# A change to a kernel

A Trainium2 kernel in Tile. Each change is traced through the code before it is run; then its result is given, and at the end why.

## The inputs

From the reference program:

~~~python
D_MODEL = 1024
BATCH = 1
SEQ = 512
DEPTH = 2
DEC_BATCH = 8
DEC_SEQ = 4
PAST_LEN = 4096
PAGE_SIZE = 128
N_MIXERS = 2
N_LRU_LAYERS = (DEPTH + 1) // 2
N_SG_LAYERS = DEPTH // 2
D_RNN = 3 * D_MODEL // 2
N_LRU_HEADS = 16
LRU_BLOCK = D_RNN // N_LRU_HEADS
CONV_W = 4
LRU_C = 8.0
CHUNK = 128
D_SG = 3 * D_MODEL // 2
N_SG_GROUPS = 16
SG_GROUP = D_SG // N_SG_GROUPS
D_FF = 4 * D_MODEL
EPS = 1e-6
kernel_name = "hawk_gmlp_interleaved_decoder_step"
_drawn_inputs = setup_inputs
def setup_inputs(seed: int = 0) -> dict:
    key = jax.random.key(seed)
    ks = iter(jax.random.split(key, 40))
    f32 = jnp.float32
    def nrm(shape, s):
        return jax.random.normal(next(ks), shape, f32) * s
    D = D_MODEL
    NL, NC, H, BS, G = N_LRU_LAYERS, N_SG_LAYERS, N_LRU_HEADS, LRU_BLOCK, N_SG_GROUPS
    a0 = jax.random.uniform(next(ks), (NL, D_RNN), f32, 0.9, 0.999)
    p = a0 ** (1.0 / LRU_C)
    return {
        "x_prompt": nrm((BATCH, SEQ, D), 1.0),
        "x_sample": nrm((DEC_BATCH, DEC_SEQ, D), 1.0),
        "c_prompt": nrm((BATCH, D), 1.0),
        "c_sample": nrm((DEC_BATCH, D), 1.0),
        "state_lru_h": nrm((NL, DEC_BATCH, D_RNN), 0.5),
        "state_lru_conv": nrm((NL, DEC_BATCH, CONV_W - 1, D_RNN), 1.0),
        "ada_w": nrm((DEPTH, D, 6 * D), 0.5 * D ** -0.5),
        "ada_b": nrm((DEPTH, 6 * D), 0.02),
        "norm_g": 1.0 + nrm((DEPTH, 4, D), 0.05),
        "lru_w_in": nrm((NL, D, 2 * D_RNN), D ** -0.5),
        "lru_conv_w": nrm((NL, CONV_W, D_RNN), CONV_W ** -0.5),
        "lru_conv_b": nrm((NL, D_RNN), 0.02),
        "lru_wa": nrm((NL, H, BS, BS), BS ** -0.5),
        "lru_ba": nrm((NL, H, BS), 0.02),
        "lru_wx": nrm((NL, H, BS, BS), BS ** -0.5),
        "lru_bx": nrm((NL, H, BS), 0.02),
        "lru_lambda": jnp.log(p) - jnp.log1p(-p),
        "lru_w_out": nrm((NL, D_RNN, D), D_RNN ** -0.5),
        "sg_w_in": nrm((NC, D, 2 * D_SG), D ** -0.5),
        "sg_b_in": nrm((NC, 2 * D_SG), 0.02),
        "sg_ln_g": 1.0 + nrm((NC, D_SG), 0.05),
        "sg_ln_b": nrm((NC, D_SG), 0.02),
        "sg_ws": nrm((NC, G, CHUNK, CHUNK), CHUNK ** -0.5),
        "sg_bs": 1.0 + nrm((NC, G, CHUNK), 0.1),
        "sg_w_out": nrm((NC, D_SG, D), D_SG ** -0.5),
        "mlp_w_up": nrm((DEPTH, D, D_FF), D ** -0.5),
        "mlp_w_down": nrm((DEPTH, D_FF, D), D_FF ** -0.5),
    }
def setup_inputs(seed=0):
    import zlib
    import numpy as np
    out = dict(_drawn_inputs(seed))
    spreads = {}
    factors = {'lru_ba': 8.0, 'lru_bx': 7.392, 'sg_b_in': 2.737, 'sg_ln_b': 2.839}
    for name, (base, spread) in spreads.items():
        noise = np.random.default_rng([zlib.crc32(name.encode()), seed]).standard_normal(out[name].shape)
        drawn = base * np.exp(spread * noise) if base else spread * noise
        out[name] = __import__('jax').numpy.asarray(drawn.astype(out[name].dtype))
    for name, factor in factors.items():
        out[name] = (out[name] * factor).astype(out[name].dtype)
    return out
~~~

## The kernel

This version passes the check below. Parts that the changes do not touch are left out, as marked.

~~~python
from contextlib import ExitStack
import concourse.bass as bass
import concourse.tile as tile
from concourse import mybir
from concourse.masks import make_identity
from concourse._compat import with_exitstack
F32 = mybir.dt.float32
F32R = mybir.dt.float32r
I32 = mybir.dt.int32
AF = mybir.ActivationFunctionType
ALU = mybir.AluOpType
PSUM = bass.MemoryType.PSUM
P = 128
D = 1024
KD = D // P
SEQ = 512
# ... lines 17 to 19 left out
T = SEQ + NSMP
HW = T // 2
HS = (slice(0, HW), slice(HW, T))
# ... lines 23 to 28 left out
XBW = 3 + SEQ + NS * 7
# ... lines 30 to 34 left out
PAIRS = ((0, 0), (0, 1), (1, 0), (1, 1), (1, 2), (2, 1), (2, 2))
def f32(ap):
    return ap.bitcast(F32)
class Clock:
    def __init__(self):
        self.now, self.tasks, self.forced = 0.0, [], 0
    def add(self, gen, delay=0):
        t = [self.now + delay, gen]
        self.tasks.append(t)
        return t
    def step(self, t):
        d = next(t[1], None)
        if d is None:
            t[1] = None
            self.tasks.remove(t)
        else:
            t[0] = self.now + d
    def tick(self, n=1):
        self.now += n
        for t in list(self.tasks):
            while t[1] is not None and t[0] <= self.now:
                self.step(t)
    def drain(self, *ts):
        self.forced += 1
        for t in ts:
            while t[1] is not None:
                self.step(t)
        self.forced -= 1
@with_exitstack
def trunk_kernel(
# ... lines 65 to 67 left out
    sg_w_in, sg_b_in, sg_ln_g, sg_ln_b, sg_ws, sg_bs, sg_w_out, mlp_w_up, mlp_w_down,
    y_prompt, y_sample, h_prompt, conv_prompt, h_sample, conv_sample, v_sample,
):
    nc = tc.nc
    V = nc.vector
    A = nc.scalar
    uid = [0]
    def nm(s):
        uid[0] += 1
        return f"{s}_{uid[0]}"
    const = ctx.enter_context(tc.tile_pool(name="const", bufs=1))
    wpool = ctx.enter_context(tc.tile_pool(name="wpool", bufs=16))
    accp = ctx.enter_context(tc.tile_pool(name="accp", bufs=3, space=PSUM))
    auxp = ctx.enter_context(tc.tile_pool(name="auxp", bufs=2, space=PSUM))
    gpool = ctx.enter_context(tc.tile_pool(name="gpool", bufs=26))
    bpool = ctx.enter_context(tc.tile_pool(name="bpool", bufs=2))
    def slot(name, dt=F32):
        return gpool.tile([P, SLOT], dt, tag="s", name=nm(name))
    def acc():
        return accp.tile([P, 2, 512], F32, tag="acc", name=nm("acc"))
    def aux():
        return auxp.tile([P, 512], F32, tag="aux", name=nm("aux"))
# ... lines 90 to 97 stand in the diff
    ones = const.tile([P, 32], F32, name="ones")
    V.memset(ones, 1.0 / 32)
    dmean = const.tile([P, P], F32, name="dmean")
    V.memset(dmean, 1.0 / D)
    sel4 = const.tile([P, 32], F32, name="sel4")
    V.tensor_tensor(sel4, ident[:, 0:32], ident[:, 32:64], op=ALU.add)
    V.tensor_tensor(sel4, sel4, ident[:, 64:96], op=ALU.add)
    V.tensor_tensor(sel4, sel4, ident[:, 96:128], op=ALU.add)
    epsc = const.tile([P, 1], F32, name="epsc")
    V.memset(epsc, EPS)
    warm = const.tile([P, 1], F32, name="warm")
    X = const.tile([P, KD, T], F32, name="X")
    HH = const.tile([P, KD, T], F32R, name="HH")
    HL = const.tile([P, KD, T], F32R, name="HL")
    HSM = const.tile([P, KD, NSMP], F32, name="HSM")
    MIX = const.tile([P, KD, T], F32, name="MIX")
    R = const.tile([P, T], F32, name="R")
    MOD = [const.tile([P, NMOD, KD, 9], F32, name=f"MOD{l}") for l in range(2)]
    AM = [[MOD[l][:, i] for i in (1, 2, 4, 5)] for l in range(2)]
    VEC = const.tile([P, KR, V_N], F32, name="VEC")
    wv_in, wv_out = lru_w_in[0], lru_w_out[0]
    class Unit:
        spare = False
        def __init__(self, pos, src, kn, cols):
            self.pos, self.src, self.kn, self.cols = pos, src, kn, cols
            kb = min(kn, 1024 // cols)
            while kn % kb:
                kb -= 1
            self.kb, self.n = kb, kb * cols
            self.npc = (kn // kb) * -(-self.n // 512)
            self.done, self.views, self.gen, self.raws = 0, [], None, []
        def dma(self, upto=None):
            for k0 in range(len(self.raws) * self.kb, self.kn if upto is None else upto, self.kb):
                raw = wtile("raw")
                nc.sync.dma_start(raw[:, 0:self.n].rearrange("p (k n) -> p k n", k=self.kb),
                                  self.src[k0 * P:(k0 + self.kb) * P, :].rearrange("(k p) n -> p k n", p=P))
                self.raws.append(raw)
        def pieces(self):
            for raw in self.raws:
                if not self.spare:
                    hi, lo = wtile("hi", F32R), wtile("lo", F32R)
                for c in range(0, self.n, 512):
# ... lines 140 to 144 left out
                    for k in range(0, st, self.cols):
                        self.views.append((h_[:, k:k + self.cols], l_[:, k:k + self.cols]))
                    A.copy(h_, raw[:, c:c + st])
                    V.tensor_tensor(l_, raw[:, c:c + st], f32(h_), op=ALU.subtract)
                    yield
        def piece(self):
            if self.gen is None:
                self.gen = self.pieces()
            next(self.gen)
            self.done += 1
            return self.done == self.npc
        def lhs(self, j):
            return [(hi[:, j * P:(j + 1) * P], lo[:, j * P:(j + 1) * P]) for hi, lo in self.views]
# ... lines 158 to 160 left out
    class Gates(Unit):
        def __init__(self, pos, w, s):
            self.pos, self.w, self.s = pos, w, s
            self.kb, self.cols, self.n, self.npc = 7, P, 7 * P, 2
            self.done, self.views, self.gen = 0, [], None
        def dma(self):
            raw = wtile("graw")
            nc.gpsimd.memset(raw[:, 0:7 * P], 0.0)
            for j in range(4):
                for kt in range(3):
                    r0, r1_ = max(96 * j, 128 * kt), min(96 * j + 96, 128 * kt + 128)
                    if r0 >= r1_:
                        continue
                    c = KT_PB[kt] * P + 96 * j - KT_M0[kt] * P
                    nc.sync.dma_start(raw[r0 - 128 * kt:r1_ - 128 * kt, c:c + 96],
                                      self.w[0, 4 * self.s + j, r0 - 96 * j:r1_ - 96 * j, :])
            self.raws = [raw]
    class Stream:
        LD, LS = 180, 80
        def __init__(self):
            self.us, self.ix, self.nd, self.ns = [], {}, 0, 0
        def put(self, key, u):
            self.ix[key] = len(self.us)
            self.us.append(u)
        def dma_to(self, i):
            while self.nd <= i:
                self.us[self.nd].dma()
                self.nd += 1
        def split_to(self, i):
            while self.ns <= i:
# ... lines 191 to 201 left out
        def dma_task(self):
            while self.nd < len(self.us):
                w = self.us[self.nd].pos - self.LD - clk.now
# ... lines 205 to 208 left out
        def split_task(self):
            while self.ns < len(self.us):
                u = self.us[self.ns]
                w = u.pos - self.LS + u.done * (self.LS - 12) / u.npc - clk.now
# ... lines 213 to 219 left out
    pos = [0]
    def plan():
        def block(name, w, k0, kn, c0, cols, at, ticks):
            st.put(name, Unit(at, w[k0 * P:(k0 + kn) * P, c0:c0 + cols], kn, cols))
# ... lines 224 to 228 left out
        def gates(s, at):
            for i, w in enumerate((lru_wa, lru_wx)):
# ... lines 231 to 259 left out
        p = mlp_plan(0, p + 288)
        wi, wo = sg_w_in[0], sg_w_out[0]
        for c in range(3):
            block(("su", c), wi, 0, KD, c * 256, 256, p + 48 * c, 0)
        p += 288
        for c in range(6):
            p = block(("sv", c), wi, 0, KD, DR + c * 256, 256, p, 96)
        for c in range(3, 6):
            p = block(("su", c), wi, 0, KD, c * 256, 256, p, 96)
        for c in range(2):
            p = block(("so", c), wo, 0, 6, c * 512, 512, p, 144)
        for c in range(2):
            block(("f", 1, c), wo, 6, 6, c * 512, 512, p + 72 * c, 0)
        mlp_plan(1, p + 288)
    plan()
    def mm3(ps, lhs, rhs, halves, ks=None, col=None):
        n = len(lhs)
        ks = range(n) if ks is None else ks
        for i in ks:
            for a, b in ((0, 0), (0, 1), (1, 0)):
                for h in halves:
# ... lines 281 to 316 stand in the diff
                nc.tensor.matmul(self.ps[:, 0:HW], dmean, p[:, 0:HW], start=True, stop=True)
                return
            n = SEQ - HW
            for j, c0, c1 in ((0, 0, P), (1, 0, P), (1, P, n)):
                nc.tensor.matmul(self.ps[0:c1 - c0, j:j + 1], p[:, c0:c1], dmean[:, 0:1], start=True, stop=True)
            for g in range(4):
                nc.tensor.matmul(self.ps[32 * g:32 * g + 32, 2:3], p[:, n:HW], dmean[:, 0:1], start=True, stop=True,
                                 tile_position=(0, 32 * g))
        def wait(self):
            while self.task[1] is not None:
                if clk.forced:
                    clk.drain(self.task)
                else:
                    yield 2
        def rstd(self, out):
            rstd(out, self.ps[:, 0:HW])
    def rstd(out, ms):
        t_ = slot("rs")[:, 0:HW]
        A.activation(out, ms, AF.Abs_reciprocal_sqrt, bias=epsc)
        A.activation(t_, out, AF.Square)
        V.scalar_tensor_tensor(t_, ms, EPS, t_, op0=ALU.add, op1=ALU.mult)
# ... lines 338 to 340 left out
        V.tensor_tensor(tmp, out, out, op=ALU.mult)
        V.scalar_tensor_tensor(tmp, tmp, -0.5, v, op0=ALU.mult, op1=ALU.mult)
        V.scalar_tensor_tensor(out, tmp, 1.5, out, op0=ALU.add, op1=ALU.mult)
    def smp(ap):
        return ap.rearrange("p k (s t) -> p k s t", t=TS)
    def smp_mod(m):
        n = m.shape[1]
        return m[:, :, 1:9].rearrange("p k (s o) -> p k s o", o=1).to_broadcast([P, n, NS, TS])
    def half_cols(h):
        return (0, HW) if h == 0 else (HW, SEQ)
    def smp_split(k0, k1):
        A.copy(HH[:, k0:k1, SEQ:T], HSM[:, k0:k1])
        V.tensor_tensor(HL[:, k0:k1, SEQ:T], HSM[:, k0:k1], f32(HH[:, k0:k1, SEQ:T]), op=ALU.subtract)
    def smp_scale(Am, k0, k1):
        n = k1 - k0
        w3 = HSM[:, k0:k1]
        V.tensor_tensor(smp(w3), smp(X[:, k0:k1, SEQ:T]), smp_mod(Am[:, k0:k1]), op=ALU.mult)
        V.tensor_tensor(w3, w3, R[:, None, SEQ:T].to_broadcast([P, n, NSMP]), op=ALU.mult)
    def smp_shift(sh, k0, k1):
        V.tensor_tensor(smp(HSM[:, k0:k1]), smp(HSM[:, k0:k1]), smp_mod(sh[:, k0:k1]), op=ALU.add)
    def scale(Am, k, c0, c1):
        wv = MIX[:, k, c0:c1]
        V.scalar_tensor_tensor(wv, X[:, k, c0:c1], Am[:, k, 0:1], R[:, c0:c1], op0=ALU.mult, op1=ALU.mult)
    def shift_split(sh, k, c0, c1):
        wv = MIX[:, k, c0:c1]
        A.activation(HH[:, k, c0:c1], wv, AF.Identity, bias=sh[:, k, 0:1])
        V.scalar_tensor_tensor(HL[:, k, c0:c1], wv, sh[:, k, 0:1], f32(HH[:, k, c0:c1]),
                               op0=ALU.add, op1=ALU.subtract)
    def ada_half_dma(sec, half, ts=None, n=4):
        ts = [] if ts is None else ts
        for k in range(2 * len(ts), 2 * (len(ts) + n), 2):
            t_ = wtile("ada")
            nc.sync.dma_start(t_.rearrange("p (a n) -> p a n", a=2),
                              ada_w[0, k * P:(k + 2) * P, sec * D + half * 512:sec * D + half * 512 + 512]
                              .rearrange("(a p) n -> p a n", p=P))
            ts.append(t_)
        return ts
    crow = wtile("crow")
# ... lines 379 to 381 left out
    r1 = wtile("r1")[0:20, :]
    nc.sync.dma_start(r1[0:8, :], norm_g.rearrange("l j d -> (l j) d"))
    nc.sync.dma_start(r1[8:20, :], ada_b.rearrange("l (j d) -> (l j) d", d=D))
    xsr = wtile("xsr")[0:NSMP, :]
# ... lines 386 to 388 left out
    def x_dma(i):
        xrow.append(wtile("xrow").rearrange("p (i n) -> p i n", i=4))
# ... lines 391 to 402 left out
    def load_vec():
        r2t.extend(wtile("r2") for _ in range(2))
        for i in range(2):
            r2, c0, c1 = r2t[i], i * 768, (i + 1) * 768
            for r, n, src in ((V_ST, 24, state_lru_conv[0].rearrange("s j d -> (s j) d")),
# ... lines 408 to 411 left out
                nc.gpsimd.dma_start(r2[r:r + n, 0:768], src[:, c0:c1])
    def vec_layout():
        for i in range(2):
            px = aux()
            for k in range(6):
                nc.tensor.transpose(px[:, k * V_N:(k + 1) * V_N], r2t[i][0:V_N, k * P:(k + 1) * P],
                                    ident[0:V_N, 0:V_N])
            V.tensor_copy(VEC[:, 6 * i:6 * i + 6, :], px[:, 0:6 * V_N].rearrange("p (k s) -> p k s", s=V_N))
    xfill = slot("fill")[:, 0:512]
    V.memset(xfill, 0.0)
    def fill(n):
        if n:
            psf = aux()
            for _ in range(n):
# ... lines 426 to 428 left out
    def x_layout(k):
        for j in range(2):
            px = aux()
            for i in range(4):
                nc.tensor.transpose(px[:, i * P:(i + 1) * P], xrow[k // 2][:, i, j * P:(j + 1) * P], ident)
            (V.tensor_copy if j else A.copy)(X[:, k + j, 0:SEQ], px)
    def x_sq(k):
        A.activation(MIX[:, k, 0:SEQ], X[:, k, 0:SEQ], AF.Square)
# ... lines 437 to 439 left out
    for i in range(2):
        cth, ci = slot("cth")[0:9, 0:512], cr[:, i * 512:(i + 1) * 512]
        A.activation(cth, ci, AF.Tanh, scale=0.5)
        V.tensor_scalar(cth, cth, 0.5, 0.5, op0=ALU.mult, op1=ALU.add)
        V.tensor_tensor(ci, ci, cth, op=ALU.mult)
    A.activation(warm[0:9], cth[:, 0:1], AF.Abs_reciprocal_sqrt)
    psc = aux()
    for k in range(KD):
        nc.tensor.transpose(psc[:, k * 16:k * 16 + 9], cr[:, k * P:(k + 1) * P], ident[0:9, 0:9])
    V.tensor_copy(scT[:, :, 0:9], psc[:, 0:P].rearrange("p (k s) -> p k s", s=16)[:, :, 0:9])
    def xs_layout():
        px = aux()
        for k in range(KD):
            nc.tensor.transpose(px[:, k * NSMP:(k + 1) * NSMP], xsr[:, k * P:(k + 1) * P], ident[0:NSMP, 0:NSMP])
        V.tensor_copy(X[:, :, SEQ:T], px[:, 0:KD * NSMP].rearrange("p (k s) -> p k s", s=NSMP))
    G1 = const.tile([P, KD, 20], F32, name="G1")
    def g1_layout():
        px = aux()
        for k in range(KD):
            nc.tensor.transpose(px[:, k * 20:(k + 1) * 20], r1[:, k * P:(k + 1) * P], ident[0:20, 0:20])
        V.tensor_copy(G1, px[:, 0:KD * 20].rearrange("p (k s) -> p k s", s=20))
    def ada_add(l, sec, kk, nq, src):
        b = G1[:, kk:kk + nq, 8 + 6 * l + sec:9 + 6 * l + sec]
        V.tensor_tensor(MOD[l][:, sec, kk:kk + nq, :], src, b.to_broadcast([P, nq, 9]), op=ALU.add)
    def ada_derive(l, idx, k0=0, k1=KD):
        g = G1[:, k0:k1, 4 * l + idx:4 * l + idx + 1].to_broadcast([P, k1 - k0, 9])
        am = AM[l][idx][:, k0:k1]
        V.scalar_tensor_tensor(am, am, 1.0 if idx % 2 == 0 else 0.0, g, op0=ALU.add, op1=ALU.mult)
        V.tensor_scalar(am, am, -0.5, None, op0=ALU.mult)
    def ada_mm(ps, ts, ks):
        for k in ks:
            for g in range(4):
                c = (k % 2) * 512 + g * P
                nc.tensor.matmul(ps[32 * g:32 * g + 32, 0:P], scT[:, k, :], ts[k // 2][:, c:c + P],
                                 start=(k == 0), stop=(k == KD - 1), tile_position=(0, 32 * g))
    def ada_half(sec, half, ts, ps=None):
        if ps is None:
# ... lines 477 to 479 left out
        A.copy(raw[:, 0:P], ps[:, 0:P])
        pt = aux()
        nc.tensor.transpose(pt[:, 0:P], raw[:, 0:P], ident)
        ada_add(0, sec, 4 * half, 4, pt[:, 0:P].rearrange("p (g s) -> p g s", g=4)[:, :, 0:9])
    def ada_gen(jobs, every):
        def load(l, blk, k):
            ts_ = [wtile("ada") for _ in range(2)]
# ... lines 487 to 491 left out
        nxt = load(*steps[0])
        yield every
        for i, (l, blk, k) in enumerate(steps):
            ts_, nxt = nxt, load(*steps[i + 1]) if i + 1 < len(steps) else None
            if k == 0:
                ps = aux()
            for g in range(4):
                nc.tensor.matmul(
                    ps[32 * g:32 * g + 32, :], scT[:, k, :], ts_[g // 2][:, (g % 2) * 512:(g % 2) * 512 + 512],
                    start=(k == 0), stop=(k == KD - 1), tile_position=(0, 32 * g))
# ... lines 502 to 505 left out
            A.copy(raw[:, 0:512], ps)
            yield 12
            pt = aux()
            for q in range(4):
                nc.tensor.transpose(pt[:, q * P:(q + 1) * P], raw[:, q * P:(q + 1) * P], ident)
            ptv = pt.rearrange("p (q g s) -> p q g s", q=4, g=4)
            for g in range(4):
                c = blk * 2048 + g * 512
                ada_add(l, c // D, (c % D) // P, 4, ptv[:, :, g, 0:9])
            for idx in ((0,), (1,), (2, 3))[blk]:
                ada_derive(l, idx)
            yield every - 12
    class Chain:
        def __init__(self, l, idx, S, h, nxt):
            self.l, self.idx, self.S, self.h, self.nxt = l, idx, S, h, nxt
            self.k = 0
            self.task = clk.add(self.run())
        def need(self, k):
            clk.forced += 1
            while self.k <= k and self.task[1] is not None:
                clk.step(self.task)
            clk.forced -= 1
        def run(self):
            h, Gm, nxt = self.h, AM[self.l][self.idx], self.nxt
            Rh = R[:, HS[h]]
            c0, c1 = half_cols(h)
            yield from self.S.wait()
            self.S.rstd(Rh)
            yield 14
            if h == 1:
                w = slot("us")
                w3 = w[:, 0:KD * NSMP].rearrange("p (k s) -> p k s", k=KD)
                V.tensor_tensor(w3, MIX[:, :, SEQ:T], R[:, None, SEQ:T].to_broadcast([P, KD, NSMP]), op=ALU.mult)
                V.tensor_tensor(smp(w3), smp(w3), smp_mod(Gm), op=ALU.mult)
                V.tensor_tensor(X[:, :, SEQ:T], X[:, :, SEQ:T], w3, op=ALU.add)
                yield 8
            S2 = None if nxt is None else Stat()
            for k in range(0, KD, 2):
                wv = MIX[:, k:k + 2, c0:c1]
                V.tensor_tensor(wv, wv, R[:, None, c0:c1].to_broadcast([P, 2, c1 - c0]), op=ALU.mult)
                for j in range(k, k + 2):
                    V.scalar_tensor_tensor(X[:, j, c0:c1], MIX[:, j, c0:c1], Gm[:, j, 0:1], X[:, j, c0:c1],
                                           op0=ALU.mult, op1=ALU.add)
                if S2 is not None:
                    S2.add2(X[:, k:k + 2, HS[h]], MIX[:, k:k + 2, HS[h]])
                yield 4
            if nxt is None:
# ... lines 553 to 557 left out
            Am, sh = AM[nxt[0]][nxt[1]], MOD[nxt[0]][:, 3 * (nxt[1] // 2)]
# ... lines 559 to 563 left out
            for k in range(0, KD, 2):
                wv = MIX[:, k:k + 2, c0:c1]
                for j in range(k, k + 2):
                    scale(Am, j, c0, c1)
                    shift_split(sh, j, c0, c1)
                self.k += 2
                yield 40
    def first_sweeps(key, chains, evac):
        for h in range(2):
            for grp in ((0, 1, 2, 3), (4, 5)):
                lhs = [st.get(key(m // 2)).lhs(m % 2) for m in grp]
                ps = [acc() for _ in range(len(grp) // 2)]
                for k in range(KD):
                    chains[h].need(k)
                    for i in range(len(grp)):
                        for a in (0, 1):
                            mm(ps[i // 2][:, i % 2, 0:HW], lhs[i][k][a], HH[:, k, HS[h]], k + a == 0, False)
                for i, m in enumerate(grp):
                    for k in range(KD):
                        mm(ps[i // 2][:, i % 2, 0:HW], lhs[i][k][0], HL[:, k, HS[h]], False, k == KD - 1)
                    if i % 2:
                        for j in range(2):
                            evac(m - 1 + j, ps[i // 2][:, j, 0:HW], h)
    def mix_add(m, ps, first):
        mv = MIX[:, m].rearrange("p (h n) -> p h n", h=2)
        if first:
            A.copy(mv, ps[:, :, 0:HW])
        else:
# ... lines 592 to 598 stand in the diff
            mm3(ps, lhs(m), rhs, (0, 1))
            mix_add(m, ps, False)
            for h in range(2):
                S[h].add(MIX[:, m, HS[h]])
        if rows:
            rows.add(both)
# ... lines 605 to 610 stand in the diff
                        mm3(ps[i // 2], lhs(m), rhs, (h,), ks=ks, col=i % 2)
                        if i % 2 and ks is parts[-1]:
                            mv = MIX[:, m - 1:m + 1, HS[h]]
                            V.tensor_tensor(mv, mv, ps[i // 2][:, :, 0:HW], op=ALU.add)
                            S[h].add2(mv, slot("sq")[:, 0:T].rearrange("p (j n) -> p j n", j=2))
                            if rows and h == 1:
                                rows.add((m - 1, m))
            if rows and h == 1:
                rows.finish(S[1])
            else:
                chains.append(Chain(l, idx, S[h], h, nxt))
        return chains
    class LastRows:
        TT = ((HW, HW + P), (HW + P, SEQ))
        def __init__(self, Gm):
            self.Gm = Gm
            self.rows = [wtile("fr") for _ in self.TT] + [slot("fs")]
        def add(self, ms):
            m = ms[0]
            for j in ms:
# ... lines 631 to 686 stand in the diff
                g = k % 4
                nc.tensor.matmul(pst[32 * g:32 * g + 32, h, 0:HW], ones, MIX[:, k, HS[h]],
                                 start=(k < 4), stop=(k >= 4), tile_position=(0, 32 * g))
    sh0, A0 = MOD[0][:, 0], AM[0][0]
    def hin_scaled(k0, k1):
        ada_derive(0, 0, k0, k1)
        V.tensor_tensor(smp(HSM[:, k0:k1]), smp(X[:, k0:k1, SEQ:T]), smp_mod(A0[:, k0:k1]), op=ALU.mult)
        smp_split(k0, k1)
        for k in range(k0, k1):
            A.activation(HH[:, k, 0:SEQ], X[:, k, 0:SEQ], AF.Identity, scale=A0[:, k, 0:1])
            V.scalar_tensor_tensor(HL[:, k, 0:SEQ], X[:, k, 0:SEQ], A0[:, k, 0:1], f32(HH[:, k, 0:SEQ]),
                                   op0=ALU.mult, op1=ALU.subtract)
    def hin_full(k0, k1):
        w3 = HSM[:, k0:k1]
        V.tensor_tensor(w3, w3, R[:, None, SEQ:T].to_broadcast([P, k1 - k0, NSMP]), op=ALU.mult)
        smp_shift(sh0, k0, k1)
        smp_split(k0, k1)
        for k in range(k0, k1):
            scale(A0, k, 0, SEQ)
            shift_split(sh0, k, 0, SEQ)
    K0, K1 = range(4), range(4, KD)
# ... lines 708 to 723 left out
    V.tensor_tensor(MIX[:, :, SEQ:T], X[:, :, SEQ:T], X[:, :, SEQ:T], op=ALU.mult)
    accs = [acc() for _ in range(3)]
    def g0_mm(m, k):
        hi, lo = (u0, u0, u1)[m].views[k]
        s = slice(P * (m % 2), P * (m % 2) + P)
        for i, (w, r) in enumerate(((hi, HH), (hi, HL), (lo, HH))):
            for h in (0, 1):
                mm(accs[m][:, h, 0:HW], w[:, s], r[:, k, HS[h]], k == 0 and i == 0, k == KD - 1 and i == 2)
# ... lines 732 to 750 left out
    sq = slot("p0")[:, 0:T].rearrange("p (h n) -> p h n", h=2)
    def sums(h):
        pst = aux()
        for k in range(KD):
            g = k % 4
            nc.tensor.matmul(pst[32 * g:32 * g + 32, 0:HW], ones, MIX[:, k, HS[h]],
                             start=(k < 4), stop=(k >= 4), tile_position=(0, 32 * g))
        A.copy(sq[:, h], pst[:, 0:HW])
    def mean_rstd(h):
        pst = aux()
        nc.tensor.matmul(pst[:, 0:HW], dmean, sq[:, h], start=True, stop=True)
        rstd(R[:, HS[h]], pst[:, 0:HW])
    gts, xbs, xcs, xhs, xls, yhs, yls = {}, {}, {}, {}, {}, {}, {}
    ux0 = st.us[st.ix["x", 0, 0]:][:2]
    ux0[0].spare = True
    for m in range(3):
# ... lines 767 to 773 left out
        V.tensor_tensor(gts[m][:, 0:T].rearrange("p (h n) -> p h n", h=2), accs[m][:, :, 0:HW],
                        R.rearrange("p (h n) -> p h n", h=2), op=ALU.mult)
        if m == 0:
            for _ in range(4):
# ... lines 778 to 785 left out
    x0 = [ux0[0].lhs(0), ux0[0].lhs(1), ux0[1].lhs(0)]
    LC = const.tile([P, KR, 4], F32, name="LC")
    def lru_consts():
        lw = slot("lw")
        def lc(i):
            return lw[:, i * KR:(i + 1) * KR]
# ... lines 792 to 797 left out
        V.tensor_tensor(z, z, lam, op=ALU.min)
        yield 1
        V.tensor_scalar(z, z, -87.0, None, op0=ALU.max)
        V.tensor_scalar(kf, z, 1.4426950408889634, 12582912.0, op0=ALU.mult, op1=ALU.add)
# ... lines 802 to 811 left out
        V.tensor_scalar(kf, kf, 127.0, 8388608.0, op0=ALU.add, op1=ALU.mult)
# ... lines 813 to 815 left out
        V.tensor_tensor(w_, pp, f32(lwi), op=ALU.mult)
        yield 2
        V.tensor_scalar(q_, w_, 2.0, None, op0=ALU.add)
        V.reciprocal(q_, q_)
        yield 2
        V.tensor_tensor(q_, q_, w_, op=ALU.mult)
        V.tensor_tensor(q2, q_, q_, op=ALU.mult)
# ... lines 823 to 829 left out
        V.scalar_tensor_tensor(pp, pp, 2.0, q_, op0=ALU.mult, op1=ALU.mult)
        V.tensor_scalar(z, lam, -1.0, 0.0, op0=ALU.mult, op1=ALU.max)
        yield 2
        V.tensor_tensor(pp, pp, z, op=ALU.add)
# ... lines 834 to 838 left out
    def xb_evac(m, ps):
        xb = xbs[m] = slot("xb")
        xs = xb[:, XS0:XBW].rearrange("p (s c) -> p s c", c=7)
        V.memset(xb[:, 0:3], 0.0)
        V.tensor_copy(xs[:, :, 0:3], VEC[:, m, V_ST:V_ST + 24].rearrange("p (s c) -> p s c", c=3))
        n = SEQ - HW
        A.copy(xb[:, 3:3 + HW], ps[:, 0, 0:HW])
        A.copy(xb[:, 3 + HW:XS0], ps[:, 1, 0:n])
        A.copy(xs[:, :, 3:7], ps[:, 1, n:HW].rearrange("p (s c) -> p s c", c=4))
        convs.append(clk.add(conv(m), 4))
    def conv(m):
# ... lines 850 to 861 left out
        xs = xb[:, XS0:XBW].rearrange("p (s c) -> p s c", c=7)
        V.scalar_tensor_tensor(xc[:, SEQ:T].rearrange("p (s c) -> p s c", c=4), xs[:, :, 3:7], w3,
# ... lines 864 to 866 left out
        xhs[m], xls[m] = slot("xh", F32R), slot("xl", F32R)
        A.copy(xhs[m][:, 0:T], xc[:, 0:T])
        yield 6
        V.tensor_tensor(xls[m][:, 0:T], xc[:, 0:T], f32(xhs[m][:, 0:T]), op=ALU.subtract)
        V.tensor_copy(CST[:, m, 0:3], xb[:, SEQ:SEQ + 3])
        V.tensor_copy(CST[:, m, 3:27].rearrange("p (s c) -> p s c", c=3), xs[:, :, 4:7])
    def g_evac(m, ps):
        gts[m] = slot("gt")
        A.activation(gts[m][:, 0:T].rearrange("p (h n) -> p h n", h=2), ps[:, :, 0:HW], AF.Gelu_apprx_tanh)
    def g_copy(m, ps):
        gts[m] = slot("gt")
        A.copy(gts[m][:, 0:T].rearrange("p (h n) -> p h n", h=2), ps[:, :, 0:HW])
    def branch(name, s, evac):
        for i, ms in ((0, (0, 1)), (1, (2,))):
            u = st.get((name, s, i))
            for j, mt in enumerate(ms):
                ps = acc()
                mm3(ps, u.lhs(j), hin_rhs, (0, 1))
                evac(3 * s + mt, ps)
    ths = {}
    def gates(s):
        clk.drain(*convs)
# ... lines 889 to 902 stand in the diff
    def chain(s, with_y=True):
        ms = range(3 * s, 3 * s + 3)
        av, tv = {}, {}
        for m in ms:
            av[m], tv[m] = (MIX[:, m], MIX[:, 3 + m]) if s == 0 else (slot("a"), slot("a2"))
            thr, thi, c2 = ths[0, m], ths[1, m], LC[:, m, 2:3]
            A.activation(av[m][:, 0:T], thr[:, 0:T], AF.Exp, scale=c2, bias=c2)
            A.activation(tv[m][:, 0:T], thr[:, 0:T], AF.Tanh, scale=c2, bias=c2)
            V.scalar_tensor_tensor(thi[:, 0:T], thi[:, 0:T], 1.0, xcs.pop(m)[:, 0:T], op0=ALU.add, op1=ALU.mult)
            yield 10
        for m in ms:
            thr = ths[0, m]
            A.activation(thr[:, 0:T], av[m][:, 0:T], AF.Square)
            V.scalar_tensor_tensor(thr[:, 0:T], thr[:, 0:T], 1.0, tv.pop(m)[:, 0:T], op0=ALU.add, op1=ALU.mult)
            yield 4
        for m in ms:
            thr = ths[0, m]
            A.activation(thr[:, 0:T], thr[:, 0:T], AF.Sqrt, scale=-1.0)
            yield 4
        for m in ms:
            mu, b, a = ths.pop((0, m)), ths.pop((1, m)), av[m]
# ... lines 924 to 940 left out
    def y_split(m, yh, yl):
        g = gts.pop(m)
        yhs[m], yls[m] = yh, yl
        A.copy(yh[:, 0:T], g[:, 0:T])
# ... lines 945 to 950 left out
    def wout(s, cs):
        rhs = [(yhs[m], yls[m]) for m in range(3 * s, 3 * s + 3)]
        for c in cs:
            u = st.get(("w", s, c))
            for j in range(2):
                ps = acc()
                mm3(ps, u.lhs(j), rhs, (0, 1))
                mix_add(2 * c + j, ps, s == 0)
    accs = [acc() for _ in range(3)]
    for m in range(3):
        mm3(accs[m], x0[m], hin_rhs, (0, 1), ks=K0)
# ... lines 962 to 971 left out
    for m in range(3):
        mm3(accs[m], x0[m], hin_rhs, (0, 1), ks=K1)
        xb_evac(m, accs[m])
    t_ada = clk.add(ada_gen([(0, 1), (0, 2)], 85))
    def g0_shift():
        pa = aux()
        for u, c0 in zip(ug0, (0, 256)):
            for k in range(KD):
                g = k % 4
                nc.tensor.matmul(pa[32 * g:32 * g + 32, c0:c0 + u.cols], scP[:, k, :], u.raw_of(k),
                                 start=(k < 4), stop=(k >= 4), tile_position=(0, 32 * g))
        w = slot("gsh")
        A.copy(w[:, 0:384], pa[:, 0:384])
# ... lines 985 to 1000 left out
    clk.drain(t_lc, t_g0)
# ... lines 1002 to 1005 left out
    clk.drain(t_c0)
# ... lines 1007 to 1009 left out
    clk.drain(t_y)
    wout(0, range(4))
    branch("x", 2, xb_evac)
    clk.drain(t_c1, clk.add(y_task(1)))
# ... lines 1014 to 1018 left out
    clk.drain(t_c2)
# ... lines 1020 to 1023 left out
    clk.drain(t_c3, t_ada, t_y)
# ... lines 1025 to 1029 left out
    def singles(ms, n):
        return [((a, b), (range(n),)) for a, b in zip(ms[::2], ms[1::2])]
    def state_out():
        for (src, n, outs) in ((HST, 9, ((0, 1, h_prompt.rearrange("l s d -> (l s) d")),
# ... lines 1034 to 1036 left out
            for b in range(3):
                pt = aux()
                for q in range(4):
                    nc.tensor.transpose(pt[0:n, q * P:(q + 1) * P], src[:, 4 * b + q, :], ident)
                o = slot("st")
                V.tensor_copy(o[0:n, 0:512], pt[0:n, :])
                for lo_, hi_, dst in outs:
                    nc.gpsimd.dma_start(dst[:, b * 512:(b + 1) * 512], o[lo_:hi_, 0:512])
                yield 30
    def final6(i, rhs, groups_a, l, idx, nxt):
        return final_proj(lambda m: st.get(("f", i, m // 4)).lhs(m % 4), rhs, (),
                          (groups_a, singles(range(8), 6)), l, idx, nxt)
    chains = final6(0, rhs, [(range(6), (range(3), range(3, 6))), ((6, 7), (range(6),))], 0, 1, (0, 2))
    def mlp(l, nxt, chains, tasks):
        for q in range(4):
            hh, hl = [None] * 8, [None] * 8
            def evac(m, ps, h=None):
                if hh[m] is None:
                    hl[m] = slot("hl", F32R)
                    hh[m] = slot("hh", F32R)
                w = slot("hf")
                if h is None:
                    dl, dh, dw = [t_[:, 0:T].rearrange("p (h n) -> p h n", h=2) for t_ in (hl[m], hh[m], w)]
                else:
                    dl, dh, dw = hl[m][:, HS[h]], hh[m][:, HS[h]], w[:, HS[h]]
                A.activation(dw, ps, AF.Relu)
                A.activation(dw, dw, AF.Square)
                A.copy(dh, dw)
                V.tensor_tensor(dl, dw, f32(dh), op=ALU.subtract)
            if q == 0:
                first_sweeps(lambda c: ("u", l, 0, c), chains, evac)
                for t in tasks:
                    clk.add(t)
            for c in range(3 if q == 0 else 0, 4):
                u = st.get(("u", l, q, c))
                for j in range(2):
                    ps = acc()
                    mm3(ps, u.lhs(j), hin_rhs, (0, 1))
                    evac(2 * c + j, ps[:, :, 0:HW])
            rhs = list(zip(hh, hl))
            if q == 3:
                return final_proj(lambda m: st.get(("d", l, 3, m // 2)).lhs(m % 2), rhs, (0, 1),
                                  (singles(range(2, 8), 8),) * 2, l, 3, nxt)
            for c in range(4):
                u = st.get(("d", l, q, c))
                for j in range(2):
                    ps = acc()
                    mm3(ps, u.lhs(j), rhs, (0, 1))
                    mix_add(2 * c + j, ps, q == 0)
    sg = {}
    def sg_prepare():
# ... lines 1088 to 1097 left out
        for b in range(2):
            wr = wtile("ws").rearrange("p (g s) -> p g s", g=8)
            nc.sync.dma_start(wr, sg_ws[0, 8 * b:8 * b + 8].rearrange("g t s -> t g s"))
            nc.gpsimd.affine_select(wr, wr, [[0, 8], [-1, P]], ALU.is_ge, 0.0, base=0, channel_multiplier=1)
            wrs.append(wr)
# ... lines 1103 to 1106 left out
        for b in range(2):
            L = wtile("lnl")[0:32, 0:768]
# ... lines 1109 to 1115 left out
            Ls.append(L)
# ... lines 1117 to 1122 left out
        for b in range(4):
            wr = wrs[b // 2]
            if b % 2 == 0:
                V.tensor_reduce(W1[:, 4 * b:4 * b + 8, 0], wr, axis=mybir.AxisListType.X, op=ALU.add)
                wt = wtile("wT")
            pt = aux()
            for q in range(4):
                nc.tensor.transpose(pt[:, q * P:(q + 1) * P], wr[:, 4 * (b % 2) + q, :], ident)
# ... lines 1131 to 1160 left out
    def spatial_gate(chains):
        vp, us = {}, {}
        vs = []
# ... lines 1164 to 1166 left out
        def u_evac(m, ps, h=None):
# ... lines 1168 to 1183 left out
        def vsmp(c, u, bt):
            pa = aux()
# ... lines 1186 to 1219 left out
        clk.drain(*vts, t_prep)
# ... lines 1221 to 1301 left out
        clk.drain(t_mix)
# ... lines 1303 to 1311 left out
        for c in range(2):
            u = st.get(("so", c))
            for j in range(4):
# ... lines 1315 to 1317 left out
                if m == 6:
                    clk.drain(t_back)
                mix_add(m, ps, True)
        clk.drain(t_back)
# ... lines 1322 to 1325 left out
        for c0, c1 in ((0, P), (P, 2 * P), (2 * P, HW)):
# ... lines 1327 to 1338 left out
    clk.drain(*[t for t in clk.tasks])
# ... lines 1340 to 1345 left out
def kernel(**inputs):
# ... lines 1347 to 1353 left out
    for name in _INS:
        a = _np.ascontiguousarray(inputs[name])
        arrays[f"in_{name}_dram"] = a
        args.append(nc.dram_tensor(f"in_{name}_dram", a.shape, _mybir.dt.from_np(a.dtype), kind="ExternalInput").ap())
    for i, (shape, dtype) in enumerate(_OUTS):
        dt = _mybir.dt.from_np(_np.dtype(dtype))
        args.append(nc.dram_tensor(f"out_{i}_dram", shape, dt, kind="ExternalOutput").ap())
# ... lines 1361 to 1364 left out
~~~

## The check

Each version is built for the chip and then run in the instruction-level simulator with its race detector on. The run must end, and the outputs must be finite and agree with the reference within bounds. A version can fail by a data race, a semaphore race, a deadlock, NaN or inf, wrong values, a read of memory that it has not written, or a refusal by the build. The simulator fills memory that was never written with NaN and refuses most reads of bytes that still belong to an earlier tile. Tile gives a tile its slot at its first write; tiles of one tag take their slots in the order in which the code first writes them, while other ready work may be reordered; a deadlock over slots is found when the kernel is built. The race detector takes semaphore waits and drains, with what follows from them, as order. Queue order serves between TensorE's matmuls and transposes, except in the row-tile case below; on another engine it does not order a compute instruction's write after an earlier compute instruction's read, whatever the distance. It also counts as data races, when nothing orders them, two engines on one PSUM bank and 32-partition quadrant, reads included; two matmuls from different row tiles of one tiling mode into one bank and quadrant; and two Pool instructions in which different Q7 cores both read or both write the same 16 partitions, the cores being counted from each operand's start partition. A wait on an engine's compute instruction covers its earlier compute instructions. Most reads of SBUF or PSUM bytes last written under another tensor's name are refused, padding included.

## Change 1, to the kernel above

~~~diff
--- before.py
+++ after.py
@@ -90,8 +90,8 @@
     def wtile(name, dt=F32):
         return wpool.tile([P, 1024], dt, tag="w", name=nm(name))
     clk = Clock()
-    def mm(out, lhsT, rhs, start, stop):
-        nc.tensor.matmul(out, lhsT, rhs, start=start, stop=stop)
+    def mm(out, lhsT, rhs, start, stop, pos=None):
+        nc.tensor.matmul(out, lhsT, rhs, start=start, stop=stop, tile_position=pos)
         clk.tick()
     ident = const.tile([P, P], F32, name="ident")
     make_identity(nc, ident)
@@ -281,36 +281,42 @@
                     mm(ps[:, h if col is None else col, 0:HW], lhs[i][a], rhs[i][b][:, HS[h]],
                        i == 0 and a + b == 0, i == n - 1 and a == 1)
     hin_rhs = [(HH[:, k], HL[:, k]) for k in range(KD)]
+    SN, RX = 2, 7
     class Stat:
-        def __init__(self, rows=False):
-            self.q, self.ps, self.n, self.rows = [], None, 0, rows
+        def __init__(self, rows=False, n=4):
+            self.q, self.ps, self.n, self.rows, self.np = [], None, 0, rows, n
             self.task = clk.add(self.pump())
-        def sq(self):
-            if self.n % 2 == 0:
-                self.cur = slot("sq")
-            return self.cur[:, (self.n % 2) * HW:(self.n % 2 + 1) * HW]
         def add(self, src, delay=6):
-            q = self.sq()
-            A.activation(q, src, AF.Square)
-            self.push(q, delay)
+            i = self.n % 2
+            if i == 0:
+                self.cur = slot("sq")[:, 0:T].rearrange("p (j n) -> p j n", j=2)
+            A.activation(self.cur[:, i], src, AF.Square)
+            self.n += 1
+            if i:
+                self.push(self.cur, delay)
         def add2(self, src, q, delay=6):
             A.activation(q, src, AF.Square)
-            self.push(q[:, 0], delay)
-            self.push(q[:, 1], delay)
+            self.n += 2
+            self.push(q, delay)
         def push(self, q, delay):
-            self.q.append((clk.now + delay, q))
-            self.n += 1
+            if self.np < 4 and 2 < self.n <= 2 * (5 - self.np):
+                V.tensor_tensor(self.q[0][1], self.q[0][1], q, op=ALU.add)
+            else:
+                self.q.append((clk.now + delay, q))
         def pump(self):
-            for i in range(2):
-                while not clk.forced and (len(self.q) < 4 * i + 4 or self.q[4 * i + 3][0] > clk.now):
+            for i in range(0, self.np, 2):
+                j = min(i + 1, self.np - 1)
+                while not clk.forced and (len(self.q) <= j or self.q[j][0] > clk.now):
                     yield 2
                 if i == 0:
                     pa = aux()
-                for g in range(4):
-                    nc.tensor.matmul(pa[32 * g:32 * g + 32, 0:HW], ones, self.q[4 * i + g][1],
-                                     start=(i == 0), stop=(i == 1), tile_position=(0, 32 * g))
+                for g in range(2 * (j - i + 1)):
+                    nc.tensor.matmul(pa[32 * g:32 * g + 32, 0:HW], ones, self.q[i + g // 2][1][:, g % 2],
+                                     start=(i == 0), stop=(i + 2 + g // 2 >= self.np), tile_position=(0, 32 * g))
             p = slot("pt")
             A.copy(p[:, 0:HW], pa[:, 0:HW])
+            if self.rows:
+                self.hook()
             yield 10
             self.ps = aux()
             if not self.rows:
@@ -592,7 +598,7 @@
             V.tensor_tensor(mv, mv, ps[:, :, 0:HW], op=ALU.add)
     def final_proj(lhs, rhs, both, groups, l, idx, nxt):
         A.activation(warm, epsc, AF.Abs_reciprocal_sqrt)
-        S = [Stat(), Stat(nxt is None)]
+        S = [Stat(n=SN), Stat(nxt is None, SN)]
         rows = LastRows(AM[l][idx]) if nxt is None else None
         for m in both:
             ps = acc()
@@ -605,6 +611,16 @@
         chains = []
         for h in range(2):
             for grp, parts in groups[h]:
+                if rows and h == 1 and grp[-1] == RX:
+                    rows.residual()
+                if rows and h == 1 and grp[-1] == KD - 1:
+                    for j, m in enumerate(grp):
+                        ps = acc()
+                        mm3(ps, lhs(m), rhs, (1,), col=0)
+                        V.tensor_tensor(MIX[:, m, HS[1]], MIX[:, m, HS[1]], ps[:, 0, 0:HW], op=ALU.add)
+                        S[1].add(MIX[:, m, HS[1]])
+                        rows.finish_tile(j)
+                    break
                 ps = [acc() for _ in range(len(grp) // 2)]
                 for ks in parts:
                     for i, m in enumerate(grp):
@@ -631,56 +647,69 @@
                 A.activation(MIX[:, j, HW:SEQ], MIX[:, j, HW:SEQ], AF.Identity, scale=self.Gm[:, j, 0:1])
             v = smp(MIX[:, m:m + 2, SEQ:T])
             V.tensor_tensor(v, v, smp_mod(self.Gm[:, m:m + 2]), op=ALU.mult)
-            if m < KD - 2:
-                clk.add(self.turn(m), 14)
-        def transposes(self, out, src, ms, c0, c1):
-            for i, m in enumerate(ms):
-                nc.tensor.transpose(out[0:c1 - c0, i * P:(i + 1) * P], src[:, m, c0:c1], ident)
-        def samples(self, out, src, m):
+            clk.add(self.turn(m, [MIX[:, j, HW:T] for j in ms]), 14)
+        def transposes(self, out, srcs, c0, c1):
+            for i, v in enumerate(srcs):
+                nc.tensor.transpose(out[0:c1 - c0, i * P:(i + 1) * P], v[:, c0 - HW:c1 - HW], ident)
+        def samples(self, out, v, m):
             g = 32 * (m % 4)
-            nc.tensor.matmul(out[g:g + 32, 0:P], src[:, m, SEQ:T], ident, start=True, stop=True, tile_position=(0, g))
-        def turn(self, m):
+            nc.tensor.matmul(out[g:g + 32, 0:P], v[:, SEQ - HW:HW], ident, start=True, stop=True, tile_position=(0, g))
+        def turn(self, m, vs, eng=A):
             pl = acc()
             for i, (c0, c1) in enumerate(self.TT):
-                self.transposes(pl[:, 0, 256 * i:256 * i + 256], MIX, (m, m + 1), c0, c1)
-            for j in (m, m + 1):
-                self.samples(pl[:, 1], MIX, j)
+                self.transposes(pl[:, 0, 256 * i:256 * i + 256], vs, c0, c1)
+            for j in range(2):
+                self.samples(pl[:, 1], vs[j], m + j)
             yield 4
+            copy = eng.copy if eng is A else eng.tensor_copy
             for i, (c0, c1) in enumerate(self.TT):
-                A.copy(self.rows[i][0:c1 - c0, m * P:(m + 2) * P], pl[0:c1 - c0, 0, 256 * i:256 * i + 256])
+                copy(self.rows[i][0:c1 - c0, m * P:(m + 2) * P], pl[0:c1 - c0, 0, 256 * i:256 * i + 256])
             g, b = 32 * (m % 4), m // 4
-            A.copy(self.rows[2][g:g + 64, b * P:(b + 1) * P], pl[g:g + 64, 1, 0:P])
-        def finish(self, S):
-            t6 = self.turn(KD - 2)
-            next(t6)
-            xr = [wtile("xr") for _ in self.TT] + [slot("xs")]
-            for i, (c0, c1) in enumerate(self.TT):
-                px = acc()
-                for b in range(2):
-                    self.transposes(px[:, b], X, range(4 * b, 4 * b + 4), c0, c1)
-                V.tensor_copy(xr[i][0:c1 - c0].rearrange("p (b n) -> p b n", b=2), px[0:c1 - c0])
-            clk.drain(S.task)
+            copy(self.rows[2][g:g + 64, b * P:(b + 1) * P], pl[g:g + 64, 1, 0:P])
+        def residual(self):
             px = aux()
             for k in range(KD):
-                self.samples(px[:, (k // 4) * P:(k // 4 + 1) * P], X, k)
-            V.tensor_copy(xr[2][:, 0:256], px[:, 0:256])
-            for _ in t6:
-                pass
+                self.samples(px[:, (k // 4) * P:(k // 4 + 1) * P], X[:, k, HW:T], k)
+            self.xs = slot("xs")
+            A.copy(self.xs[:, 0:256], px[:, 0:256])
+        def finish_tile(self, j):
+            n = SEQ - HW
+            if j == 0:
+                self.w = slot("lw")[:, 0:T].rearrange("p (j n) -> p j n", j=2)
+            m, w = KD - 2 + j, self.w[:, j]
+            V.tensor_scalar(w[:, 0:n], MIX[:, m, HW:SEQ], self.Gm[:, m, 0:1], None, op0=ALU.mult)
+            V.tensor_tensor(smp(self.w[:, j:j + 1, n:HW]), smp(MIX[:, m:m + 1, SEQ:T]), smp_mod(self.Gm[:, m:m + 1]),
+                            op=ALU.mult)
+        def finish(self, S):
+            pxs = [acc() for _ in self.TT]
+            def xt(i):
+                c0, c1 = self.TT[i]
+                for b in range(2):
+                    self.transposes(pxs[i][:, b], [X[:, j, HW:T] for j in range(4 * b, 4 * b + 4)], c0, c1)
+            xt(0)
+            t6 = self.turn(KD - 2, [self.w[:, 0], self.w[:, 1]])
+            S.hook = lambda: next(t6)
+            clk.drain(S.task)
             rt = slot("rt")
             r, t_, ms = rt[:, 0:3], rt[:, 4:7], S.ps[:, 0:3]
             A.activation(r, ms, AF.Abs_reciprocal_sqrt, bias=epsc)
             A.activation(t_, r, AF.Square)
             V.scalar_tensor_tensor(t_, ms, EPS, t_, op0=ALU.add, op1=ALU.mult)
             V.scalar_tensor_tensor(r, t_, -3.0, r, op0=ALU.add, op1=ALU.mult)
-            for i, (n, w) in enumerate(((P, D), (SEQ - HW - P, D), (P, 256))):
-                x = xr[i][0:n, 0:w]
-                V.scalar_tensor_tensor(x, self.rows[i][0:n, 0:w], r[0:n, i:i + 1], x, op0=ALU.mult, op1=ALU.add)
-                if i < 2:
-                    nc.sync.dma_start(y_prompt[0, self.TT[i][0]:self.TT[i][1], :], x)
-                else:
-                    for b in range(2):
-                        nc.sync.dma_start(y_sample.rearrange("s t (b g c) -> b g (s t) c", b=2, g=4)[b],
-                                          x[:, b * P:(b + 1) * P])
+            xt(1)
+            for _ in t6:
+                pass
+            for i, nr, cs in ((0, P, (0, 512, D)), (2, P, (0, 256)), (1, SEQ - HW - P, (0, 512, D))):
+                for b, (c, c_) in enumerate(zip(cs, cs[1:])):
+                    o = self.rows[i][0:nr, c:c_]
+                    V.scalar_tensor_tensor(o, o, r[0:nr, i:i + 1], pxs[i][0:nr, b] if i < 2 else self.xs[:, 0:256],
+                                           op0=ALU.mult, op1=ALU.add)
+                    if i < 2:
+                        nc.sync.dma_start(y_prompt[0, self.TT[i][0]:self.TT[i][1], c:c_], o)
+                    else:
+                        for b in range(2):
+                            nc.gpsimd.dma_start(y_sample.rearrange("s t (b g c) -> b g (s t) c", b=2, g=4)[b],
+                                                o[:, b * P:(b + 1) * P])
     def sum_mm(ks):
         for h in range(2):
             for k in ks:
@@ -889,14 +918,36 @@
         convs.clear()
         for wi in range(2):
             u = st.get(("c", s, wi))
-            for mt in range(3):
+            rhs = [(xhs[3 * s + kt], xls[3 * s + kt]) for kt in range(3)]
+            lhs = {p: u.views[i] for i, p in enumerate(PAIRS)}
+            ps = [None] * 3
+            lo_, hi_ = slice(0, 64), slice(64, P)
+            def diag(kt, prods):
+                for a, b in prods:
+                    for h in range(2):
+                        mm(ps[kt][:, h, 0:HW], lhs[kt, kt][a], rhs[kt][b][:, HS[h]], a + b == 0, a == 1)
+            def corners(kt):
+                for a, b in ((0, 0), (0, 1), (1, 0)):
+                    for h in range(2):
+                        nc.tensor.matmul(ps[kt + 1][:, h, 0:HW], lhs[kt, kt + 1][a][hi_], rhs[kt][b][hi_, HS[h]],
+                                         start=False, stop=False, tile_position=(64, 0))
+                        clk.tick(0.4)
+                        mm(ps[kt][:, h, 0:HW], lhs[kt + 1, kt][a][lo_], rhs[kt + 1][b][lo_, HS[h]],
+                           False, False, (0, 0))
+            def evac(mt):
                 m = 3 * s + mt
-                ps = acc()
-                idx = [(i, kt) for i, (kt, mm_) in enumerate(PAIRS) if mm_ == mt]
-                mm3(ps, [u.views[i] for i, _ in idx], [(xhs[3 * s + kt], xls[3 * s + kt]) for _, kt in idx], (0, 1))
                 th = ths[wi, m] = slot("th")
-                A.activation(th[:, 0:T].rearrange("p (h n) -> p h n", h=2), ps[:, :, 0:HW], AF.Tanh,
+                A.activation(th[:, 0:T].rearrange("p (h n) -> p h n", h=2), ps[mt][:, :, 0:HW], AF.Tanh,
                              scale=0.5, bias=LC[:, m, wi:wi + 1])
+            for kt in range(3):
+                ps[kt] = acc()
+                diag(kt, ((0, 0), (0, 1)))
+                if kt:
+                    corners(kt - 1)
+                    diag(kt - 1, ((1, 0),))
+                    evac(kt - 1)
+            diag(2, ((1, 0),))
+            evac(2)
     def y_prod(m, mu):
         V.tensor_tensor(gts[m][:, 0:T], mu[:, 0:T], gts[m][:, 0:T], op=ALU.mult)
     mus = {}
~~~

### Trace

1. Hunks in order.
- `mm` gains `pos`, passed as `tile_position`.
- `Stat`: squares go in pairs into a `[P,2,HW]` view, in `final_proj` one of gpool tag "s". With `n=2` pairs are pre-added on VectorE. `pump` uses `pa` (tag "aux") and calls `self.hook()`.
- `final_proj` builds `Stat(n=SN)`, and gains a last-group path with `rows.residual()` and `finish_tile`.
- `LastRows`: `turn` takes source lists, and `finish` keeps two "acc" tiles `pxs` beside `pl`. Results are written in place in `self.rows`, and sample stores move to `nc.gpsimd`.
- `gates`: `diag`/`corners` with 64-row tiles at (64,0) and (0,0) on three "acc" tiles.

2. Shapes. `HW + P < SEQ = 512` and 8 samples of 4 tokens give T = 544, HW = 272, n = 240. `TT` = (272,400), (400,512). An "acc" tile is 2 banks, with 3 slots. "aux" is one bank, with 2 slots.

3. `Stat` with np = 2. The merge condition is `2 < self.n <= 6`.
- n=2 appends q[0], n=4 and n=6 add into q[0], n=8 appends q[1].
- `pump` has one trip, i=0, j=1. It waits for `len(self.q) > 1`, which needs n=8, so both adds are traced first.
- g = 0..3 reads q[0][:,0], q[0][:,1], q[1][:,0], q[1][:,1], each with start true and stop `2+g//2 >= 2` true, one quadrant each. All 8 tiles are summed once.
- With np = 4: trip 0 has start true and stop false (2 or 3 < 4). Trip 2 has start false and stop true. This is the old grouping.
- In `mlp`, `both=(0,1)` gives two `add` calls per half: n=1, then n=2 with one push. Three `add2` or `add` pairs follow. Both halves of `cur` are written before the push, so the sum is complete.

4. Last group, l=1, h=1, `grp=(6,7)`. `RX = 7` and `KD-1 = 7`, so both branches fire.
- `residual` writes `px` columns 0:128 (k=0..3) and 128:256 (k=4..7), quadrant k%4. Later `start=True` matmuls clear bits only, and nothing accumulates.
- X half 1 is not updated, since `rows.finish` replaces the `Chain`.
- `finish_tile` writes `w[:,0:240]` and `240:272` for j=0,1 and leaves MIX unscaled; `S[1].add` is traced before it and squares raw values. `break` falls through to `rows.finish`.

5. Is `hook` set before use? S[1] reaches two queue entries at m=7. `finish_tile(1)` and `xt(0)` call `nc.tensor` directly and never tick, so `S.hook = ...` is set before `clk.drain(S.task)`. Only S[1] has `rows` true.

6. "acc" slots in `finish`.
- The last `rows.add((4,5))` schedules `turn(4)` at delay 14 with a second part 4 ticks later. The m=6 `mm3` ticks 8×3 = 24 times, so it completes before `finish`.
- Live tiles are `pxs[0]`, `pl` (first written in `hook`) and `pxs[1]` (first written by `xt(1)`): three tiles in three slots. The slots they replace are freed by reads traced earlier.
- "aux": `px` is freed by its copy, then `pa` and `S.ps` take the two slots. No cycle over slots forms.
- `rows[i]` columns 768:1024 and `rows[2][64:128,128:256]` are written by `t6` before the final `scalar_tensor_tensor`. That instruction has one PSUM tensor input, which is legal. The inner `for b` rebinding is reset by `enumerate`.

7. `gates` values. Heads are 96 wide: rows 0-95, 96-191, 192-287, 288-383.
- Block (0,1): k rows 96-127, m columns 128-191, inside `hi_`.
- Block (1,0): k rows 128-191 are partitions 0-63, inside `lo_`.
- Block (1,2): rows 192-255 are partitions 64-127, inside `hi_`.
- Block (2,1): rows 256-287 are partitions 0-31, inside `lo_`.
- The rest of `raw` is zero from the `memset`. `lhs[kt, kt+1]` feeds `ps[kt+1]` as `PAIRS` is (kt, mt). Tile rows 64 and 0 match the operands' start partitions.
- Each bank gets start at `diag` (0,0) and stop at the final (1,0), so the arithmetic matches the old `mm3`.

8. `corners`: do two row tiles of one mode write one bank? The Trainium skill, "PSUM — Partial Sum Buffer", states that different row tiles cannot access one bank at once, that software must synchronise them, and that such writes raise a collision. The trace order for one `wi` is:
- kt=0: `diag(0)` into ps[0].
- kt=1: `diag(1)` into ps[1]. Then `corners(0)` writes ps[1] from row tile (64,0) and ps[0] from row tile (0,0). Then `diag(0,(1,0))` and `evac(0)`.
- kt=2: `diag(2)`. Then `corners(1)` writes ps[2] from (64,0) and ps[1] from (0,0).
- Inside one `corners` call the two row tiles use different tiles, hence different banks.
- Across calls, `ps[1][:, h, 0:HW]` takes six matmuls from (64,0) and then six from (0,0). All have K=64 and M=128, so all four quadrants of both banks are written.

9. What lies between those two sets on TensorE?
- Two full-array matmuls into ps[0] and four into ps[2] lie between them.
- Each (64,0) write is queue-ordered before a full-mode matmul, and that matmul before the (0,0) write. The check, however, lists two matmuls from different row tiles of one mode into one bank and quadrant as a race, with only waits and drains as order.
- The only candidate is a wait on TensorE whose chain passes through a TensorE instruction after `corners(0)`.

10. Does `ps[2] = acc()` supply that wait?
- `evac(0)` waits on `diag(0,(1,0))`, which covers `corners(0)`. If ps[2] took ps[0]'s slot, `diag(2)` would wait on `evac(0)` and the chain would close.
- The pool has `bufs=3` and only ps[0] and ps[1] are live. The third slot holds an older tile whose reader was traced before `corners(0)`.
- For wi=1 that tile is wi=0's ps[2]. Its `evac(2)` waits on wi=0's last matmul, which precedes wi=1's `corners(0)`. For wi=0 it is an earlier `branch` tile, or before `gates(2)` and `gates(3)` a `wout` tile.
- The slot wait therefore covers nothing of this trip's `corners(0)`.
- Operand waits concern `xhs`, `xls` and the split weights, which `clk.drain(*convs)` and `st.get` traced earlier.
- A background task's TensorE instruction with a suitable wait could fall in the gap on some trips. The gap is about six ticks and recurs for 4 sets × 2 gates = 8 trips, and no printed line provides such a wait on each. The pair on ps[1] stays unordered.

11. Remaining places. `tile_position=None` in the default `mm` is exercised by every full matmul, and the Trainium skill does not say how the builder treats it. The gpsimd stores are plain copies of the same shapes as before. Pool sizes are unchanged, and slot use grows by `lw` and `xs` only.

12. Weighing. Steps 3 to 7 close on values, first writes and slots. Steps 8 to 10 leave a PSUM conflict: ps[1] is written from row tile (64,0) in `corners(0)` and from (0,0) in `corners(1)` with no semaphore between them. It is met in layer 0's gates, before any of the changed tail. The doubt is whether the six full-array matmuls in between count as order. The forecast is a data race on ps[1]'s banks.

Verdict before the run: it fails with a data race (chance of passing: 36 in 100).

### Result

The version failed with a data race.

~~~text
PsumBankConflict: PSUM bank conflict (core 0): PE WRITE(acc_148_1271) and the earlier PE WRITE(acc_148_1271) both use PSUM bank 4, partitions 0-31, and nothing orders them: the earlier instruction is PE instruction #694 and engine PE is only synchronized with PE instructions through #677. PSUM collision: two Tensor Engine matmuls from different row tiles (stationary operands at SBUF partitions 64 and 0, tiling mode 64x128) write the same PSUM bank quadrant (partitions 0-127 and 0-127) without ordering. The PE array runs different row tiles of one tiling mode concurrently; on trn2 this is NRT error 1004 (PSUM_COLLISION) at 4 or more fp32 columns per matmul and silently wrong sums at 1-2 columns.
Prior Instruction I-1284 :  PE Matmult wait:S[DVE_49]>=152 out=[dt.float32@acc_148_1271_set:[[1024, 128], [1, 272]]] in=[dt.float32r@xh_113_972_set+36608:[[572, 64], [1, 272]], dt.float32r@lo_134_1140_set+65664:[[1024, 64], [1, 128]]] start_tensor_calc=False stop_tensor_calc=False tile_size=(64, 128) tile_position=(64, 0) 
Current Instruction I-1300 :  PE Matmult out=[dt.float32@acc_148_1271_set:[[1024, 128], [1, 272]]] in=[dt.float32r@xh_125_1073_set:[[572, 64], [1, 272]], dt.float32r@hi_133_1139_set+640:[[1024, 64], [1, 128]]] start_tensor_calc=False stop_tensor_calc=False tile_size=(64, 128) tile_position=(0, 0) 
~~~

## Trying a fix

Steps 8 to 10 found this. `acc_148_1271` is ps[1]. Prior I-1284 (#694) is `corners(0)` from tile (64, 0), current I-1300 is `corners(1)` from (0, 0), and PE is synchronized only through #677. One side must leave the 64-row mode.

~~~diff
--- before.py
+++ after.py
@@ -933,6 +933,7 @@
                                          start=False, stop=False, tile_position=(64, 0))
                         clk.tick(0.4)
-                        mm(ps[kt][:, h, 0:HW], lhs[kt + 1, kt][a][lo_], rhs[kt + 1][b][lo_, HS[h]],
-                           False, False, (0, 0))
+                        rows_, pos_ = (lo_, (0, 0)) if kt == 0 else (slice(0, P), None)
+                        mm(ps[kt][:, h, 0:HW], lhs[kt + 1, kt][a][rows_], rhs[kt + 1][b][rows_, HS[h]],
+                           False, False, pos_)
             def evac(mt):
                 m = 3 * s + mt
~~~

ps[1] then takes 64-row matmuls only from (64, 0), ps[0] only from (0, 0), ps[2] only from (64, 0). The added stationary rows 64 to 127 of block (2, 1) are zero from the `memset`, so sums hold, and no slot is added. `corners(0)` keeps both row tiles and `corners(1)` keeps (64, 0). The remaining risk is a fault in the changed `Stat` or `LastRows` tail, which the first race stopped short of; the trace's checks there make passing likely. Chance of passing: 80 in 100.

The patched version passed the check.

The run confirms that without 64-row (0, 0) writes into `ps[1]` the race is gone; the version was not run on a chip. This cures the fault, giving up the (64, 0)/(0, 0) row-tile pairing in `corners(1)`. The first try's "must leave the 64-row mode" is too strong: a semaphore wait covering the earlier write would also serve. No second such place is printed: `ps[0]` and `ps[2]` each meet one row tile.

## Why change 1 failed

The rule comes from the message and from the Trainium skill, "PSUM — Partial Sum Buffer": different row tiles must not write one bank together, and software must synchronise them. TensorE queue order does not serve across row tiles of one tiling mode on one bank and quadrant. Before the change these lines used full-array `mm3`, so no two row tiles existed.

A true overlap would harm a chip (error 1004). Whether it can arise across six full-array matmuls, this check does not show.

The trace in hindsight. Steps 8 to 10 decided it. The result settles step 12's doubt for the checker: intervening full-array matmuls are no order.

False steps:
- Step 5, "`finish_tile(1)` and `xt(0)` call `nc.tensor` directly": `finish_tile` issues only VectorE instructions.
- Step 8, "`ps[1][:, h, 0:HW]` takes six matmuls": three per `h` from each row tile, six over both banks.
- Step 10, "about six ticks": 7.8 after the last (64,0) write into `ps[1]`, 9.2 for the reported pair.
- Step 11, "grows by `lw` and `xs` only": `slot("xs")` existed before.
- Step 11, "exercised by every full matmul": only the matmuls issued through `mm` pass it; the `dmean` matmul in `mean_rstd`, for one, calls `nc.tensor.matmul` directly.

Step 2's T and step 10's "4 sets" and "earlier `branch` tile" rested on left-out lines; the message confirms 272. The patched version keeps the code of steps 3 to 6. Of step 7's it changes only block (2,1), which is now read over all 128 rows.

To carry over. When a change splits matmuls into row tiles, list for each PSUM tile every `tile_position` row that writes it over the whole loop, not only within one call. Two rows of one tiling mode on one bank and quadrant need a wait or drain between them that covers the earlier write. Otherwise the pair must be avoided, for example by a PSUM tile for each row tile or by making one of the two a full-array matmul.
